# A change to a kernel

A Trainium2 kernel in raw Bass. Each change is traced through the code before it is run; then its result is given, and at the end why.

## The inputs

From the reference program:

~~~python
D_MODEL = 1024
BATCH = 1
SEQ = 512
DEPTH = 2
CHUNK = 64
N_MIXERS = 4
GROUP_WIDTH = D_MODEL // N_MIXERS
MIX_WIDTH = N_MIXERS * GROUP_WIDTH
GM_HEADS = 4
GM_HEAD_DIM = GROUP_WIDTH // GM_HEADS
GM_BLOCK = 128
MLA_HEADS = 4
MLA_NOPE_DIM = 64
MLA_ROPE_DIM = 32
MLA_QK_DIM = MLA_NOPE_DIM + MLA_ROPE_DIM
MLA_V_DIM = GROUP_WIDTH // MLA_HEADS
MLA_Q_RANK = 192
MLA_KV_RANK = 128
ROPE_THETA = 10000.0
ATTN_BLOCK = 128
S5_GROUP = 16
S5_GROUPS = GROUP_WIDTH // S5_GROUP
S5_STATE = 64
S5_DT_MIN = 1e-3
S5_DT_MAX = 1e-1
HG_HEADS = 4
HG_DK = GROUP_WIDTH // HG_HEADS
HG_DV = GROUP_WIDTH // HG_HEADS
D_FF = 2816
CONV_W = 3
DN_ALPHA = (2 * DEPTH) ** 0.25
DN_BETA = (8 * DEPTH) ** -0.25
ADA_SCALE = 0.25
IN_SIZES = (GROUP_WIDTH, GROUP_WIDTH, MLA_Q_RANK, MLA_KV_RANK, MLA_ROPE_DIM,
            GROUP_WIDTH, GROUP_WIDTH, GROUP_WIDTH, GROUP_WIDTH, GROUP_WIDTH)
IN_COLS = sum(IN_SIZES)
IN_SPLITS = tuple(sum(IN_SIZES[:i + 1]) for i in range(len(IN_SIZES) - 1))
~~~

The reference program's inputs, by name, type and shape:

~~~text
x: float32 [1, 512, 1024]
c: float32 [1, 1024]
ln_in_g: float32 [1024]
ln_in_b: float32 [1024]
hg_lb_logits: float32 [2, 256]
w_ada: float32 [2, 1024, 6144]
b_ada: float32 [2, 6144]
w_in: float32 [2, 1024, 2144]
gm_ln_g: float32 [2, 256]
gm_ln_b: float32 [2, 256]
gm_ws: float32 [2, 4, 128, 128]
gm_bs: float32 [2, 4, 128]
mla_q_norm: float32 [2, 192]
mla_kv_norm: float32 [2, 128]
mla_w_uq: float32 [2, 192, 384]
mla_w_ukv: float32 [2, 128, 512]
s5_a_re: float32 [2, 16, 64]
s5_a_im: float32 [2, 16, 64]
s5_b_re: float32 [2, 16, 64, 16]
s5_b_im: float32 [2, 16, 64, 16]
s5_c_re: float32 [2, 16, 16, 64]
s5_c_im: float32 [2, 16, 16, 64]
s5_d: float32 [2, 256]
s5_log_step: float32 [2, 16]
s5_w_glu: float32 [2, 256, 256]
s5_b_glu: float32 [2, 256]
hg_norm_g: float32 [2, 256]
merge_g: float32 [2, 1024]
w_out: float32 [2, 1024, 1024]
ln1_g: float32 [2, 1024]
ln1_b: float32 [2, 1024]
w_up: float32 [2, 1024, 5632]
conv_w: float32 [2, 3, 5632]
conv_b: float32 [2, 5632]
w_down: float32 [2, 2816, 1024]
ln2_g: float32 [2, 1024]
ln2_b: float32 [2, 1024]
~~~

## The kernel

This version passes the check below. Parts that the changes do not touch are left out, as marked.

~~~python
from contextlib import ExitStack
import concourse.bass as bass
from concourse import mybir
F32 = mybir.dt.float32
F32R = mybir.dt.float32r
I32 = mybir.dt.int32
ALU = mybir.AluOpType
ACT = mybir.ActivationFunctionType
AX_X = mybir.AxisListType.X
P = 128
D = 1024
T = 512
L = 2
KD = D // P
NB = T // P
CHUNK = 64
NCH = T // CHUNK
GW = 256
CT = GW // P
QR = 192
QH = QR // 2
ROPE = 32
NOPE = 64
QK = NOPE + ROPE
HEADS = 4
HD = 64
ST = 8
# ... lines 28 to 31 left out
SCALE = float(QK) ** -0.5
LEVELS = [32, 16, 8, 4, 2, 1]
NEG = -1.0e30
# ... lines 35 to 41 left out
RING = 4
AHEAD = RING - 1
SLOT = KD * P
# ... lines 45 to 50 left out
MOD_L = 48
MOD_PRE = MOD_BODY = L * MOD_L // (L + 1)
MOD_EARLY = 8
ARING = 2
assert MOD_PRE * (L + 1) == L * MOD_L and MOD_PRE % ARING == 0
DOWN_DONE = [KD - 1] + list(range(KD - 1))
# ... lines 57 to 64 stand in the diff
      ("s5_are", CT * 64), ("s5_aim", CT * 64), ("s5_ls", CT * 64), ("s5_bre", CT * 64), ("s5_bim", CT * 64),
      ("s5_cre", ST * 16), ("s5_cim", ST * 16), ("s5_sre", ST), ("s5_sim", ST), ("s5_sls", ST),
      ("s5_d", CT), ("w_glu", CT * GW), ("b_glu", CT), ("hg_lb", CT * L), ("hg_sel", CT * L), ("hg_g", CT),
      ("merge", KD), ("ln1_g", KD), ("ln1_b", KD)]
# ... lines 69 to 80 left out
def trunk(nc, x, consts, c_row, par_a, par_b, w_ada, w_in, w_out, w_up, w_down, out):
    ctx = ExitStack()
    with ctx:
        def sb(name, shape, dt=F32):
            return ctx.enter_context(nc.sbuf_tensor(name, shape, dt))
        banks = [ctx.enter_context(nc.psum_tensor(f"bank{i}", [P, T], F32)) for i in range(8)]
# ... lines 87 to 90 left out
        xa = sb("xa", [P, KD, T])
        hm, hm_r = twins("hm", [P, KD, T])
        ym, ym_r = twins("ym", [P, KD, T])
        ring, ring_r = twins("ring", [P, RING, SLOT])
        ada = sb("ada", [P, ARING, D])
# ... lines 96 to 106 left out
        st = sb("st", [P, 64])
        small = sb("small", [P, 96])
        scr, scr_r = twins("scr", [P, SCRATCH])
        idle = sb("idle", [P, 128])
        taken = [0]
        def carve(n, at=None):
            a = taken[0] if at is None else at
            if at is None:
                taken[0] += n
            assert a + n <= SCRATCH, a + n
            return scr[:, a:a + n]
        def tiles(ap, n, w=T):
            return ap.rearrange("p (n w) -> p n w", w=w)
        sg = tiles(carve(CT * T), CT)
        qt = tiles(carve(CT * T), CT)
# ... lines 122 to 124 left out
        kro = tiles(carve(2 * T), 2)
        avt = tiles(carve(NB * GW), NB, GW)
        tab0 = taken[0]
        cos_t = tiles(carve(ST * T), ST)
        sin_t = tiles(carve(ST * T), ST)
        tab1 = taken[0]
# ... lines 131 to 142 stand in the diff
        gg = tiles(carve(2 * T), 2)
        pout = tiles(carve(4 * T), 4)
        hh = tiles(carve(2 * T), 2)
        kc = tiles(carve(CT * T, s50), CT)
# ... lines 147 to 154 stand in the diff
        dg = tiles(carve(2 * T), 2)
        yh = tiles(scr_r[:, 0:KD * T], KD)
        wh0 = KF * T
        wh = tiles(scr_r[:, wh0:wh0 + RING * SLOT], RING, SLOT)
        hf = tiles(carve(KF * T, 0), KF)
        cv0 = wh0 + RING * SLOT
        cv = tiles(carve(6 * T, cv0), 6)
# ... lines 162 to 170 stand in the diff
        ada_in = [ctx.enter_context(nc.semaphore(f"ada_in{i}")) for i in range(ARING)]
        landed = [ctx.enter_context(nc.semaphore(f"landed{i}")) for i in range(RING)]
        S = {
            **sems("const_in", "para_in", "parb_in", "x_in", "chunk_used", "c_in", "layer_done", "mixers_done", "out_done"),
            **sems("dve_chain", "act_chain", "pool_chain"),
            **sems("silu_ready", "ada_used", "mod_ready", "ln_par", "ln_sq", "ln_stat", "ln_var", "ln_sd",
# ... lines 177 to 183 left out
            **sems("q_mm", "q_out", "k_mm", "k_out", "v_mm", "v_out", "sc_mm", "sc_max", "sc_exp", "sc_norm", "pt_mm", "pt_out",
# ... lines 185 to 195 left out
        def c_f(name, a=0, n=None):
            o, w = CF_AT[name]
            return cf[:, o + a:o + (w if n is None else a + n)]
        ident = c_f("ident")
# ... lines 200 to 205 stand in the diff
            carried[0] += 1
            return idle[:, carried[0] - 1:carried[0]]
        def wait_apart(eng, s, value):
            eng.wait_ge(s, value)
            carry[eng]()
        class Chain:
            def __init__(self, eng, s, per_layer):
                self.eng, self.s, self.per, self.l, self.n, self.base = eng, s, per_layer, 0, 0, 0
            def post(self, ins):
                self.n += 1
                ins.then_inc(self.s, 1)
                return ins
            def settle(self):
                self.eng.wait_ge(self.s, self.l * self.per + (self.base + self.n))
            def settle_apart(self):
                wait_apart(self.eng, self.s, self.l * self.per + (self.base + self.n))
            def link(self, ins):
                self.post(ins)
                self.settle()
            def layer(self, l):
                self.base, self.n, self.l = self.base + self.n, 0, l
            def close(self, ins):
                assert self.per > self.n, self.n
                ins.then_inc(self.s, self.per - self.n)
        @block.sync
        def _(sp):
# ... lines 232 to 245 stand in the diff
                def load(n):
                    kind, j = ORDER[n]
                    sp.wait_ge(S["chunk_used"], l * NVIRT + (n + 1))
                    src = {"win": w_in, "out": w_out, "up": w_up, "down": w_down}[kind]
                    sp.dma_start(ring[:, n % RING, :], src[l, j]).then_inc(landed[n % RING], 16)
                for n in range(FIRST_UP):
                    load(n)
                    if n == 4:
                        sp.wait_ge(S["layer_done"], l + 1)
                        sp.dma_start(pb[:, :], par_b[l]).then_inc(S["parb_in"], 16)
                    for i in mods_after(n):
                        sp.wait_ge(S["ada_used"], l * MOD_BODY + (MOD_PRE + i - ARING + 1))
                        sp.dma_start(ada[:, i % ARING, :], w_ada[l + 1, i]).then_inc(ada_in[i % ARING], 16)
                used0 = sp.snap(l * NVIRT + (FIRST_UP + 1))
                with sp.Fori(0, NP2) as i:
                    used = sp.snap(used0 + i * 4)
                    need = [used] + [sp.snap(used + r) for r in range(1, 4)]
                    for r in range(4):
                        n = FIRST_UP + r
                        sp.wait_ge(S["chunk_used"], need[r])
                        sp.dma_start(ring[:, n % RING, :], w_up[l, i * 4 + r]).then_inc(landed[n % RING], 16)
                for n in range(FIRST_DOWN, NCHUNK):
                    load(n)
            sp.wait_ge(S["ln_x"], (2 * L + 1) * KD)
            sp.dma_start(out, xa[:, :, :]).then_inc(S["out_done"], 16)
            sp.wait_ge(S["out_done"], 16)
        @block.tensor
        def _(pe):
            mm = nc.tensor.matmul
            carry[pe] = lambda: mm(banks[7][:, 63:64], ones, ones[:, 0:1], start=True, stop=True)
            def chunk(l, n):
                need = l * (16 * SLOT_TOTAL[n % RING]) + 16 * (n // RING + 1)
                pe.wait_ge(landed[n % RING], need)
# ... lines 279 to 306 left out
            mm(banks[7][:, 63:64], ones, ones[:, 0:1], start=True, stop=True).then_inc(S["chunk_used"], RING - 1)
# ... lines 308 to 310 left out
            with pe.Fori(0, L) as l:
                for k in range(KD):
                    pe.wait_ge(S["h_ready"], (2 * l) * KD + (k + 1))
                def s5_b(t):
# ... lines 315 to 317 left out
                    else:
                        pe.wait_ge(S["s5_pin"], l * ST + t)
                    c, q = t // 4, t % 4
                    rows = slice(32 * q, 32 * q + 32)
# ... lines 322 to 325 left out
                def s5_c(t):
                    pe.wait_ge(S["s5_h"], l * ST + (t + 1))
                    c, q = t // 4, t % 4
                    rows = slice(32 * q, 32 * q + 32)
# ... lines 330 to 379 left out
                for c in range(CT):
                    if c:
                        pe.wait_ge(S["hg_s"], l * CT + 1)
                    for par in range(2):
                        rows = slice(64 * par, 64 * par + 64)
# ... lines 385 to 388 left out
                step = 0
                for lv in range(len(LEVELS) + 1):
                    for c in range(CT):
                        if lv < len(LEVELS):
                            pe.wait_ge(S["hg_lqk"], l * (2 * len(LEVELS)) + step + 1)
                        if step == 0:
                            pe.wait_ge(S["s5_gate"], l + 1)
                        if step >= 2:
                            pe.wait_ge(S["hg_lcp"], l * 14 + step - 1)
                        for hp in range(2):
# ... lines 399 to 406 stand in the diff
                pe.wait_ge(S["hg_lcp"], l * 14 + 14)
                pe.wait_ge(S["hg_s"], l * CT + CT)
                for c in range(CT):
                    for n in range(1, NCH):
                        mm(banks[4 + c][:, n * 64:(n + 1) * 64], sbd[:, c * NCH + n, :], qe[:, c, n * 64:(n + 1) * 64],
# ... lines 412 to 441 left out
                for h in range(HEADS):
                    if h == 0:
                        pe.wait_ge(S["hg_done"], l + 1)
                    if h >= 2:
                        pe.wait_ge(S["q_out"], l * HEADS + h - 1)
# ... lines 447 to 453 left out
                for h in range(HEADS):
                    if h >= 2:
                        pe.wait_ge(S["k_out"], l * HEADS + h - 1)
                    mm(banks[4 + h % 2][0:NOPE, :], wkv[:, h * NOPE:(h + 1) * NOPE], ckv[:, 0, :], start=True, stop=True)\
                        .then_inc(S["k_mm"], 1)
                for b in range(NB):
                    if b == 1:
                        pe.wait_ge(S["k_out"], l * HEADS + HEADS)
# ... lines 462 to 464 left out
                    mm(bank[:, 0:GW], ckv[:, 0, b * P:(b + 1) * P], wkv[:, GW:2 * GW], start=True, stop=True)\
                        .then_inc(S["v_mm"], 1)
                def scores(i):
                    h, b = i // NB, i % NB
                    if i == 0:
# ... lines 470 to 480 stand in the diff
                    pe.wait_ge(S["sc_norm"], l * 16 + i + 1)
# ... lines 482 to 488 stand in the diff
                    h, b = i // NB, i % NB
                    pe.wait_ge(S["pt_out"], l * 16 + i + 1)
                    for k in range(b + 1):
                        last = mm(banks[4 + h // 2][64 * (h % 2):64 * (h % 2) + 64, b * P:(b + 1) * P],
# ... lines 493 to 505 stand in the diff
                    for hp in range(2):
                        for b in range(NB):
                            h = 2 * c + hp
                            last = mm(banks[2 + c][64 * hp:64 * hp + 64, b * P:(b + 1) * P],
# ... lines 510 to 515 left out
                for g in range(4):
                    pe.wait_ge(S["r_diag"], l * 7 + 4 + g)
                    mm(banks[g][:, :], ones, dg[:, g % 2, :], start=True, stop=True).then_inc(S["r_bcast"], 1)
# ... lines 519 to 570 left out
                mm(banks[7][:, 63:64], ones, ones[:, 0:1], start=True, stop=True).then_inc(S["chunk_used"], NVIRT - NCHUNK)
# ... lines 572 to 575 left out
        def _(v):
# ... lines 577 to 579 left out
            def norm(n):
# ... lines 581 to 596 left out
                for k in range(KD):
                    ch.post(V.tensor_tensor(xa[:, k, :], xa[:, k, :], banks[0][:, :], ALU.mult))
                ch.settle()
# ... lines 600 to 616 stand in the diff
            def rows_rstd(n_stat, n_sd, cols, width, inv_n, eps, dst):
                v.wait_ge(S["r_stat"], n_stat)
                V.tensor_scalar(st[:, dst:dst + width], banks[7][:, cols:cols + width], inv_n, eps, ALU.mult, ALU.add)\
# ... lines 620 to 622 left out
            def diagonals(r, cols, last_inc):
                for b in range(NB):
                    ins = V.tensor_scalar(dg[:, r, b * P:(b + 1) * P], ident, st[:, cols[b]:cols[b] + 1], None, ALU.mult)
                if last_inc:
                    ins.then_inc(S["r_diag"], 1)
# ... lines 628 to 643 stand in the diff
                v.wait_ge(S["para_in"], 16 * l + 16)
                W = lambda i: sp_[:, i * P:(i + 1) * P]
                are, aim = p_a("s5_are"), p_a("s5_aim")
# ... lines 647 to 702 left out
                for j in range(L):
                    ins = V.tensor_tensor(small[:, 46 + 2 * j:48 + 2 * j], lg[:, :, j], small[:, 44:46], ALU.subtract)
                ins.then_inc(S["s5_par"], 1)
                def s5_in(t):
                    v.wait_ge(S["s5_b"], l * ST + t + 1)
                    v.wait_ge(S["s5_tab"], l * ST + t + 1)
                    if t:
                        v.wait_ge(S["s5_bp"], l * ST + t)
# ... lines 711 to 715 left out
                def s5_out(t):
                    v.wait_ge(S["s5_bp"], l * ST + t + 1)
                    if t:
                        v.wait_ge(S["s5_h"], l * ST + t)
# ... lines 720 to 728 left out
                def s5_skip(c):
                    v.wait_ge(S["s5_c"], l * ST + 4 * c + 4)
                    V.scalar_tensor_tensor(ym[:, 4 + c, :], ym[:, 4 + c, :], p_a("s5_d", c, 1), banks[4 + c][:, :],
                                           ALU.mult, ALU.add).then_inc(S["s5_y"], 1)
                for i in range(MOD_EARLY):
# ... lines 734 to 744 stand in the diff
                ch.post(V.tensor_tensor(mod[:, 16:40], mods[:, bass.ds(l * MOD_L + 16, 24)], c_f("b_ada")[:, bass.ds(l * MOD_L + 16, 24)], ALU.add))
                ch.post(V.tensor_tensor(g2p[:, :], mods[:, bass.ds(l * MOD_L + 40, 8)], c_f("b_ada")[:, bass.ds(l * MOD_L + 40, 8)], ALU.add))
                ch.settle()
# ... lines 748 to 773 left out
                for c in range(CT):
                    b3 = bc[:, c, :].rearrange("p (n t) -> p n t", t=CHUNK)
                    ins = V.tensor_tensor(sg[:, c, :].rearrange("p (n t) -> p n t", t=CHUNK),
# ... lines 777 to 784 left out
                V.tensor_tensor(ke[:, 1, :], ke[:, 1, :], kc[:, 1, :], ALU.mult).then_inc(S["hg_ke"], 1)
# ... lines 786 to 789 left out
                for c in range(CT):
                    ins = V.tensor_tensor(ym[:, 4 + c, :], ym[:, 4 + c, :], pout[:, c, :], ALU.mult)
                    ins.then_inc(S["s5_done"], 1)
                v.wait_ge(S["hg_zero"], l + 1)
                for c in range(CT):
                    v.wait_ge(S["hg_u"], l * CT + c + 1)
                    for n in range(1, NCH):
                        src_bank = banks[4 + (n - 1) % 2]
                        b = (n - 1) // 2
                        for hp in range(2):
# ... lines 800 to 804 left out
                            else:
                                ins = V.scalar_tensor_tensor(new, sbd[r, c * NCH + n - 1, 64 * hp:64 * hp + 64],
                                                             dec[r, c, n - 1:n], add, ALU.mult, ALU.add)
# ... lines 808 to 847 stand in the diff
                        diagonals(hp, [24 + 8 * c + 2 * b + hp for b in range(NB)], hp == 1)
                    v.wait_ge(S["r_bcast"], l * 9 + 2 * c + 2)
                for c in range(CT):
                    ch.post(V.scalar_tensor_tensor(ym[:, 6 + c, :], ym[:, 6 + c, :], p_a("hg_g", c, 1), banks[c][:, :],
# ... lines 852 to 855 left out
                V.tensor_tensor(ym[:, 7, :], ym[:, 7, :], banks[5][:, :], ALU.mult).then_inc(S["hg_done"], 1)
# ... lines 857 to 859 left out
                V.tensor_scalar(st[:, 44:48], banks[7][:, 76:80], 1.0 / P, 1e-6, ALU.mult, ALU.add).then_inc(S["r_var"], 1)
# ... lines 861 to 877 left out
                for h in range(HEADS):
                    v.wait_ge(S["q_mm"], l * HEADS + h + 1)
                    ch.post(V.tensor_tensor(qh[0:QK, h, :], banks[2 * (h % 2)][0:QK, :], c_f("rope_c")[0:QK, :], ALU.mult))
                    ch.post(V.tensor_tensor(ptt[NOPE:QK, h % 2, :], banks[2 * (h % 2) + 1][NOPE:QK, :],
                                            c_f("rope_s")[NOPE:QK, :], ALU.mult))
# ... lines 883 to 900 stand in the diff
                        softmax_max(i)
                    if i:
                        softmax_norm(i - 1)
                v.wait_ge(S["proj_out"], l * NPROJ + AV1 + 1)
                bn = small[:, 0:24].rearrange("p (b s) -> p b s", b=NB)
                ag = small[:, 24:32].rearrange("p (b s) -> p b s", b=NB)
                v.wait_ge(S["s5_h"], l * ST + ST)
# ... lines 908 to 913 left out
                V.tensor_scalar(st[:, 56:60], ag[:, :, 1], 1e-5, None, ALU.add).then_inc(S["gm_var"], 1)
# ... lines 915 to 923 left out
                for b in range(NB):
                    ins = V.tensor_tensor(avt[:, b, :], avt[:, b, :], p_a("gm_b"), ALU.add)
                ins.then_inc(S["gm_vn"], 1)
                v.wait_ge(S["gm_mm"], l + 1)
                for c in range(CT):
                    for b in range(NB):
                        cols = slice(b * P, (b + 1) * P)
# ... lines 931 to 933 left out
                for c in range(CT):
                    ins = V.tensor_tensor(ym[:, c, :], ym[:, c, :], kc[:, c, :], ALU.mult)
# ... lines 936 to 954 left out
                V.memset(small[:, 90:91], 0.0).then_inc(S["mixers_done"], 1)
# ... lines 956 to 985 left out
                def inner_low(half, tile, need):
                    v.wait_ge(S["f_hi"], need)
                    V.tensor_tensor(hs[:, 2 + half, :], tile, hs[:, half, :].bitcast(F32), ALU.subtract).then_inc(S["f_lo"], 1)
# ... lines 989 to 999 left out
                V.memset(small[:, 94:95], 0.0).then_inc(S["layer_done"], 1)
                ch.close(V.memset(idle_col(), 0.0))
        @block.scalar
        def _(a):
# ... lines 1004 to 1006 left out
            def norm_square(before, n, k):
                if before is not None:
                    a.wait_ge(S["resid"], before + (n + 1))
                A(hm[:, k, :], xa[:, k, :], ACT.Square).then_inc(S["ln_sq"], 1)
            def norm(n):
                a.wait_ge(S["ln_var"], n)
                A(st[:, 8:12], st[:, 8:12], ACT.Sqrt).then_inc(S["ln_sd"], 1)
# ... lines 1014 to 1021 left out
            a.wait_ge(S["x_in"], 16)
# ... lines 1023 to 1025 left out
            def weights_high(l, q):
                n = FIRST_OUT + q
                a.wait_ge(landed[n % RING], l * (16 * SLOT_TOTAL[n % RING]) + 16 * (n // RING + 1))
                A(wh[:, n % RING, :], ring[:, n % RING, :], ACT.Identity).then_inc(S["w_hi"], 1)
            with a.Fori(0, L) as l:
# ... lines 1031 to 1036 stand in the diff
                A(W(5), W(1), ACT.Exp)
                A(small[:, 32:40], small[:, 0:8], ACT.Exp)
                A(W(6), W(4), ACT.Sin, scale=-TWO_PI, bias=c_f("half_pi"))
                A(W(7), W(3), ACT.Sin, scale=-TWO_PI).then_inc(S["s5_trig"], 1)
                def turning(t):
                    a.wait_ge(S["s5_turn"], l * ST + t + 1)
                    ch.link(A(cos_t[:, t, :], sin_t[:, t, :], ACT.Abs))
                    A(sin_t[:, t, :], sin_t[:, t, :], ACT.Sin, scale=-TWO_PI)
                    A(cos_t[:, t, :], cos_t[:, t, :], ACT.Sin, scale=-TWO_PI, bias=c_f("half_pi")).then_inc(S["s5_tab"], 1)
                for j in range(NPROJ):
# ... lines 1047 to 1049 left out
                    if j == ST // 2:
                        a.wait_ge(S["s5_par"], l + 1)
                        A(small[:, 46:50], small[:, 46:50], ACT.Exp).then_inc(S["s5_ang"], 1)
# ... lines 1053 to 1055 left out
                    if j in (U0, U1):
                        A(ym[:, 4 + j - U0, :], bank[:, :], ACT.Identity).then_inc(S["proj_out"], 1)
                    elif j in (F0, F1):
                        A(sg[:, j - F0, :], bank[:, :], ACT.Sigmoid).then_inc(S["proj_out"], 1)
                    elif j in (Q0, Q1):
                        A(qt[:, j - Q0, :], bank[:, :], ACT.Identity).then_inc(S["proj_out"], 1)
                    elif j in (I0, I1):
                        A(vtok[:, :, (j - I0) * P:(j - I0 + 1) * P], tok, ACT.Identity).then_inc(S["proj_out"], 1)
                    elif j in (G0, G1):
                        A(ym[:, 6 + j - G0, :], bank[:, :], ACT.Sigmoid).then_inc(S["proj_out"], 1)
                    elif j == CKV:
                        A(ckv[:, 0, :], bank[:, :], ACT.Identity).then_inc(S["proj_out"], 1)
                    elif j in (CQ0, CQ1):
                        A(cq[0:QH, j - CQ0, :], bank[0:QH, :], ACT.Identity)
                        A(kro[NOPE:QK, j - CQ0, :], banks[6][NOPE:QK, :], ACT.Identity).then_inc(S["proj_out"], 1)
                    elif j in (AV0, AV1):
                        A(avt[:, :, (j - AV0) * P:(j - AV0 + 1) * P], tok, ACT.Gelu_apprx_tanh).then_inc(S["proj_out"], 1)
                    else:
                        A(ym[:, j - AU0, :], bank[:, :], ACT.Gelu_apprx_tanh).then_inc(S["proj_out"], 1)
                for c in range(CT):
                    a.wait_ge(S["s5_y"], l * CT + c + 1)
                    A(ym[:, 4 + c, :], ym[:, 4 + c, :], ACT.Gelu_apprx_tanh).then_inc(S["s5_gelu"], 1)
                a.wait_ge(S["s5_glu"], l + 1)
                A(pout[:, 0, :], banks[0][:, :], ACT.Sigmoid, bias=p_a("b_glu", 0, 1))
                A(pout[:, 1, :], banks[1][:, :], ACT.Sigmoid, bias=p_a("b_glu", 1, 1)).then_inc(S["s5_gate"], 1)
                a.wait_ge(S["hg_f"], l * CT + CT)
                A(sg[:, 0, :], bc[:, 0, :], ACT.Ln)
                A(sg[:, 1, :], bc[:, 1, :], ACT.Ln).then_inc(S["hg_lnf"], 1)
                a.wait_ge(S["hg_arg"], l * CT + CT)
                for c in range(CT):
                    A(ke[:, c, :], sg[:, c, :], ACT.Exp)
                A(qe[:, 0, :], bc[:, 0, :], ACT.Exp)
                A(qe[:, 1, :], bc[:, 1, :], ACT.Exp).then_inc(S["hg_exp"], 1)
                a.wait_ge(S["hg_ktr"], l + 1)
                A(ketok[:, 0, :], banks[2][:, :], ACT.Identity)
# ... lines 1091 to 1097 stand in the diff
                a.wait_ge(S["r_var"], l * 3 + 1)
                A(st[:, 24:40], st[:, 24:40], ACT.Sqrt).then_inc(S["r_sd"], 1)
                a.wait_ge(S["r_stat"], l * 3 + 1)
# ... lines 1101 to 1104 left out
                A(st[:, 40:48], st[:, 40:48], ACT.Sqrt).then_inc(S["r_sd"], 1)
                for h in range(HEADS):
                    a.wait_ge(S["k_mm"], l * HEADS + h + 1)
                    A(kt[0:NOPE, h, :], banks[4 + h % 2][0:NOPE, :], ACT.Identity).then_inc(S["k_out"], 1)
# ... lines 1109 to 1133 stand in the diff
                a.wait_ge(S["gm_var"], l + 1)
                A(st[:, 56:60], st[:, 56:60], ACT.Sqrt).then_inc(S["gm_sd"], 1)
                a.wait_ge(S["mla_done"], l * CT + CT)
                a.wait_ge(S["s5_done"], l * CT + CT)
# ... lines 1138 to 1142 left out
                A(hm[:, 1, :], ym[:, 1, :], ACT.Square).then_inc(S["r_sq"], 1)
                a.wait_ge(S["r_var"], l * 3 + 3)
                A(st[:, 24:40], st[:, 24:40], ACT.Sqrt).then_inc(S["r_sd"], 1)
                for q in range(AHEAD):
                    weights_high(l, q)
                for k in range(KD):
                    a.wait_ge(S["y_out"], l * KD + (k + 1))
                    A(yh[:, k, :], ym[:, k, :], ACT.Identity).then_inc(S["y_hi"], 1)
# ... lines 1151 to 1155 left out
                with a.Fori(0, NP2) as i:
                    for r in range(4):
# ... lines 1158 to 1160 left out
                        A(cv[:, r, :], banks[2 + r][:, :], ACT.Identity, scale=pb[:, bass.ds(m * 3 + (o + 2), 1)],
                          bias=pb[:, bass.ds(m + ob, 1)]).then_inc(S["up_tap"], 1)
# ... lines 1163 to 1166 left out
                        a.wait_ge(landed[n % RING], l * (16 * SLOT_TOTAL[n % RING]) + i * 16 + 16 * (n // RING + 1))
                        A(wh[:, n % RING, :], ring[:, n % RING, :], ACT.Identity).then_inc(S["w_hi"], 1)
# ... lines 1169 to 1176 left out
                with a.Fori(0, KF // 4 - 1) as i:
                    for r in range(4):
# ... lines 1179 to 1181 left out
                        a.wait_ge(landed[n % RING], l * (16 * SLOT_TOTAL[n % RING]) + i * 16 + 16 * (n // RING + 1))
                        A(wh[:, n % RING, :], ring[:, n % RING, :], ACT.Identity).then_inc(S["w_hi"], 1)
# ... lines 1184 to 1193 left out
        def _(g):
# ... lines 1195 to 1205 left out
            with g.Fori(0, L) as l:
                ch.layer(l)
                wait_apart(g, S["ada_used"], l * MOD_L + 2 * KD)
# ... lines 1209 to 1215 left out
                for t in range(ST):
# ... lines 1217 to 1221 left out
                    G.tensor_tensor(sin_t[:, t, :], sin_t[:, t, :], cos_t[:, t, :], ALU.subtract).then_inc(S["s5_turn"], 1)
                def add_in(t):
                    g.wait_ge(S["s5_pin"], l * ST + (t + 1))
                    if t:
                        g.wait_ge(S["s5_pout"], l * ST + t)
                    G.tensor_tensor(bp[:, 0, :], pin[:, 0, :], pin[:, 1, :], ALU.add)
                    G.tensor_tensor(bp[:, 1, :], pin[:, 2, :], pin[:, 3, :], ALU.subtract).then_inc(S["s5_bp"], 1)
                def add_out(t):
                    g.wait_ge(S["s5_pout"], l * ST + (t + 1))
                    if t:
                        g.wait_ge(S["s5_c"], l * ST + t)
# ... lines 1233 to 1255 left out
def kernel(**inputs):
# ... lines 1257 to 1260 left out
    def cols(v):
# ... lines 1262 to 1319 left out
    const = {
# ... lines 1321 to 1323 left out
        "mask_q": np.tile(p < CHUNK, (P, 1)), "mask_k": np.tile(np.where(p >= CHUNK, NEG, 0.0), (P, 1)),
# ... lines 1325 to 1329 left out
    const.update(b_ada=cols(a["b_ada"].reshape(-1)), lng=cols(a["ln_in_g"]), lnb=cols(a["ln_in_b"]))
# ... lines 1331 to 1350 left out
~~~

## The check

Each version is built for the chip and then run in the instruction-level simulator with its race detector on. The run must end, and the outputs must be finite and agree with the reference within bounds. A version can fail by a data race, a semaphore race, a deadlock, NaN or inf, wrong values, a read of memory that it has not written, or a refusal by the build. The simulator fills memory that was never written with NaN and refuses most reads of bytes that still belong to an earlier tile. The race detector takes semaphore waits and drains, with what follows from them, as order. Queue order serves between TensorE's matmuls and transposes, except in the row-tile case below; on another engine it does not order a compute instruction's write after an earlier compute instruction's read, whatever the distance. It also counts as data races, when nothing orders them, two engines on one PSUM bank and 32-partition quadrant, reads included; two matmuls from different row tiles of one tiling mode into one bank and quadrant; and two Pool instructions in which different Q7 cores both read or both write the same 16 partitions, the cores being counted from each operand's start partition. A wait on an engine's compute instruction covers its earlier compute instructions. Most reads of SBUF or PSUM bytes last written under another tensor's name are refused, padding included.

## Change 1, to the kernel above

~~~diff
--- before.py
+++ after.py
@@ -57,8 +57,8 @@
 def mods_after(j):
     if j < MOD_EARLY // 2:
         return range(2 * j, 2 * j + 2)
-    if 6 <= j < 6 + ST:
-        return range(MOD_EARLY + 3 * (j - 6), MOD_EARLY + 3 * (j - 5))
+    if 5 <= j < 5 + ST:
+        return range(MOD_EARLY + 3 * (j - 5), MOD_EARLY + 3 * (j - 4))
     return range(0)
 PA = [("gm_g", GW), ("gm_b", GW), ("gm_ws", HEADS * P), ("gm_bs", CT * P),
       ("q_norm", 2), ("kv_norm", 1), ("w_uq", 2 * HEADS * QK), ("w_uqs", 2 * HEADS * ROPE), ("w_ukv", 2 * GW),
@@ -131,12 +131,12 @@
         att = tiles(carve(HEADS * T, tab0), HEADS)
         sbd = tiles(carve(CT * NCH * P, tab0 + HEADS * T), CT * NCH, P)
         ketok = tiles(carve(CT * T, tab0 + HEADS * T + CT * NCH * P), CT)
-        ee = tiles(carve(2 * T, tab0 + HEADS * T + CT * NCH * P + CT * T), 2)
+        ee = tiles(carve(4 * T, tab0 + HEADS * T + CT * NCH * P + CT * T), 4)
         qh = tiles(carve(HEADS * T, tab0), HEADS)
         kt = tiles(carve(HEADS * T, tab0 + HEADS * T), HEADS)
         vb = tiles(carve(NB * GW, tab0 + 2 * HEADS * T), NB, GW)
         ptt = tiles(carve(2 * T, tab0 + 2 * HEADS * T + NB * GW), 2)
-        assert tab0 + HEADS * T + CT * NCH * P + CT * T + 2 * T <= tab1
+        assert tab0 + HEADS * T + CT * NCH * P + CT * T + 4 * T <= tab1
         s50 = taken[0]
         pin = tiles(carve(4 * T), 4)
         bp = tiles(carve(2 * T), 2)
@@ -147,8 +147,8 @@
         bc = tiles(carve(CT * T, s50 + CT * T), CT)
         ke = tiles(carve(CT * T, s50 + 2 * CT * T), CT)
         qe = tiles(carve(CT * T, s50 + 3 * CT * T), CT)
-        pp = tiles(carve(2 * T, s50 + 8 * T), 2)
-        qk2 = tiles(carve(2 * T, s50 + 12 * T), 2)
+        pp = tiles(carve(3 * T, s50 + 8 * T), 3)
+        qk2 = tiles(carve(4 * T, s50 + 10 * T), 4)
         bd = carve(2 * CT * P).rearrange("p (r c n) -> p r c n", r=2, n=P)
         cbd = carve(2 * ST * 32).rearrange("p (r s n) -> p r s n", r=2, n=32)
         sp_ = carve(12 * P, s50 + 6 * T)
@@ -162,9 +162,12 @@
         hs0 = cv0 + 6 * T
         hs = tiles(scr_r[:, hs0:hs0 + 4 * T], 4)
         assert hs0 + 4 * T <= taken[0] - 2 * T and taken[0] == SCRATCH
-        early = [ym[:, 2 * i:2 * i + 2, :].rearrange("p a t -> p (a t)") for i in range(KD // 2)]
+        early = [ring[:, i, :] for i in range(RING)]
+        early += [ym[:, 2 * i:2 * i + 2, :].rearrange("p a t -> p (a t)") for i in range(KD // 2)]
         early += [scr[:, i * D:(i + 1) * D] for i in range((SCRATCH - 2 * T) // D)]
-        early = early[:MOD_PRE - 2 * ARING]
+        early += [ada[:, i, :] for i in range(ARING)]
+        assert len(early) >= MOD_PRE and SLOT == D
+        early = early[-MOD_PRE:]
         early_in = [ctx.enter_context(nc.semaphore(f"early_in{i}")) for i in range(len(early))]
         def sems(*names):
             return {n: ctx.enter_context(nc.semaphore(n)) for n in names}
@@ -200,6 +203,7 @@
         ones = c_f("ones")
         level_mask = c_f("levels").bitcast(I32).rearrange("p (v t) -> p v t", t=P)
         block = ctx.enter_context(nc.Block())
+        sc_banks = [banks[0], banks[1], banks[6]]
         carry = {}
         carried = [0]
         def idle_col():
@@ -232,14 +236,10 @@
             sp.dma_start(silu_c[:, :], c_row).then_inc(S["c_in"], 16)
             sp.dma_start(cf[:, :], consts).then_inc(S["const_in"], 16)
             for i in range(MOD_PRE):
-                if i < len(early):
-                    sp.dma_start(early[i], w_ada[0, i]).then_inc(early_in[i], 16)
-                    if i == 3:
-                        sp.dma_start(xa[:, :, :], x).then_inc(S["x_in"], 16)
-                    continue
-                if i >= len(early) + ARING:
-                    sp.wait_ge(S["ada_used"], i - ARING + 1)
-                sp.dma_start(ada[:, i % ARING, :], w_ada[0, i]).then_inc(ada_in[i % ARING], 16)
+                sp.dma_start(early[i], w_ada[0, i]).then_inc(early_in[i], 16)
+                if i == 1:
+                    sp.dma_start(xa[:, :, :], x).then_inc(S["x_in"], 16)
+            sp.wait_ge(S["ada_used"], RING)
             with sp.Fori(0, L) as l:
                 sp.wait_ge(S["mixers_done"], l + 1)
                 sp.dma_start(pa[:, :], par_a[l]).then_inc(S["para_in"], 16)
@@ -399,8 +399,8 @@
                             rows = slice(64 * hp, 64 * hp + 64)
                             for b in range(NB):
                                 cols = slice(b * P, (b + 1) * P)
-                                left = qk2[rows, c, cols] if lv < len(LEVELS) else kc[rows, c, cols]
-                                right = qk2[rows, c, cols] if lv < len(LEVELS) else qt[rows, c, cols]
+                                left = qk2[rows, 2 * (lv % 2) + c, cols] if lv < len(LEVELS) else kc[rows, c, cols]
+                                right = qk2[rows, 2 * (lv % 2) + c, cols] if lv < len(LEVELS) else qt[rows, c, cols]
                                 last = mm(banks[2 * (step % 2) + hp][:, cols], left, right, start=True, stop=True)
                         last.then_inc(S["hg_lmm"], 1)
                         step += 1
@@ -470,11 +470,11 @@
                         pe.wait_ge(S["q_out"], l * HEADS + HEADS)
                         pe.wait_ge(S["v_out"], l * NB + NB)
                         pe.wait_ge(S["k_out"], l * HEADS + HEADS)
-                    if i >= 2:
-                        pe.wait_ge(S["sc_exp"], l * 16 + i - 1)
-                    mm(banks[i % 2][:, 0:(b + 1) * P], qh[0:QK, h, b * P:(b + 1) * P], kt[0:QK, h, 0:(b + 1) * P],
+                    if i >= 3:
+                        pe.wait_ge(S["sc_exp"], l * 16 + i - 2)
+                    mm(sc_banks[i % 3][:, 0:(b + 1) * P], qh[0:QK, h, b * P:(b + 1) * P], kt[0:QK, h, 0:(b + 1) * P],
                        start=True, stop=False, skip_group_check=True)
-                    mm(banks[i % 2][:, b * P:(b + 1) * P], c_f("mask_q")[0:1, :], c_f("mask_k")[0:1, :], start=False,
+                    mm(sc_banks[i % 3][:, b * P:(b + 1) * P], c_f("mask_q")[0:1, :], c_f("mask_k")[0:1, :], start=False,
                        stop=True, skip_group_check=True).then_inc(S["sc_mm"], 1)
                 def turn(i):
                     b = i % NB
@@ -482,7 +482,7 @@
                     if i >= 2:
                         pe.wait_ge(S["pt_out"], l * 16 + i - 1)
                     for k in range(b + 1):
-                        last = nc.tensor.transpose(banks[2 + i % 2][:, k * P:(k + 1) * P], pp[:, i % 2, k * P:(k + 1) * P],
+                        last = nc.tensor.transpose(banks[2 + i % 2][:, k * P:(k + 1) * P], pp[:, i % 3, k * P:(k + 1) * P],
                                                    ident)
                     last.then_inc(S["pt_mm"], 1)
                 def values(i):
@@ -493,13 +493,13 @@
                                   vb[:, k, h * HD:(h + 1) * HD], ptt[:, i % 2, k * P:(k + 1) * P],
                                   start=(k == 0), stop=(k == b))
                     last.then_inc(S["pv_mm"], 1)
-                for i in range(16 + 2):
+                for i in range(16 + 3):
                     if i < 16:
                         scores(i)
-                    if 1 <= i < 17:
-                        turn(i - 1)
-                    if i >= 2:
-                        values(i - 2)
+                    if 2 <= i < 18:
+                        turn(i - 2)
+                    if i >= 3:
+                        values(i - 3)
                 pe.wait_ge(S["gm_vn"], l + 1)
                 wsT = p_a("gm_ws").rearrange("p (h i) -> p h i", i=P)
                 for c in range(CT):
@@ -600,17 +600,12 @@
                 for k in range(KD):
                     V.tensor_tensor(xa[:, k, :], xa[:, k, :], banks[1][:, :], ALU.subtract).then_inc(S["ln_normed"], 1)
             def modulation(f, dst):
-                slot = f % ARING
-                if f < len(early):
-                    w = early[f]
-                    v.wait_ge(early_in[f], 16)
-                else:
-                    w = ada[:, slot, :]
-                    v.wait_ge(ada_in[slot], 16 * ((f - len(early)) // ARING + 1))
+                w = early[f]
+                v.wait_ge(early_in[f], 16)
                 V.scalar_tensor_tensor(w, w, 1.0, silu_c[:, :], ALU.mult, ALU.mult, accum_out=dst).then_inc(S["ada_used"], 1)
             def modulation_body(l, i):
                 slot = i % ARING
-                v.wait_ge(ada_in[slot], l * (16 * MOD_BODY // ARING) + 16 * ((MOD_PRE - len(early) + i) // ARING + 1))
+                v.wait_ge(ada_in[slot], l * (16 * MOD_BODY // ARING) + 16 * (i // ARING + 1))
                 V.scalar_tensor_tensor(ada[:, slot, :], ada[:, slot, :], 1.0, silu_c[:, :], ALU.mult, ALU.mult,
                                        accum_out=mods[:, bass.ds(l * MOD_BODY + (MOD_PRE + i), 1)])\
                     .then_inc(S["ada_used"], 1)
@@ -628,16 +623,16 @@
             v.wait_ge(S["const_in"], 16)
             V.tensor_scalar(ga[:, :, :], c_f("lng", 0, 2 * KD).rearrange("p (a b) -> p a b", a=2), ALPHA, None, ALU.mult)\
                 .then_inc(S["ln_par"], 1)
+            V.memset(small[:, 90:91], 0.0).then_inc(S["mixers_done"], 1)
+            V.memset(small[:, 91:92], 0.0).then_inc(S["layer_done"], 1)
             v.wait_ge(S["silu_ready"], 1)
-            for i in range(2 * KD):
+            for i in range(MOD_PRE - KD):
                 modulation(i, mods[:, i:i + 1])
             norm(1)
-            for i in range(2 * KD, MOD_PRE):
+            for i in range(MOD_PRE - KD, MOD_PRE):
                 modulation(i, mods[:, i:i + 1])
             V.memset(small[:, 88:89], 0.0).then_inc(S["up_conv"], 4)
             V.memset(small[:, 89:90], 0.0).then_inc(S["up_h"], 2)
-            V.memset(small[:, 90:91], 0.0).then_inc(S["mixers_done"], 1)
-            V.memset(small[:, 91:92], 0.0).then_inc(S["layer_done"], 1)
             with v.Fori(0, L) as l:
                 ch.layer(l)
                 v.wait_ge(S["ln_x"], (2 * l + 1) * KD)
@@ -734,11 +729,13 @@
                     modulation_body(l, i)
                 for t in range(ST + 1):
                     if t < ST:
+                        modulation_body(l, MOD_EARLY + 3 * t)
                         s5_in(t)
-                        for i in range(3):
-                            modulation_body(l, MOD_EARLY + 3 * t + i)
+                        modulation_body(l, MOD_EARLY + 3 * t + 1)
                     if t:
                         s5_out(t - 1)
+                    if t < ST:
+                        modulation_body(l, MOD_EARLY + 3 * t + 2)
                 s5_skip(0)
                 s5_skip(1)
                 v.wait_ge(S["ada_used"], l * MOD_BODY + (MOD_PRE + MOD_BODY))
@@ -808,40 +805,49 @@
                         if n < NCH - 1:
                             ch.link(ins)
                     ins.then_inc(S["hg_s"], 1)
-                step = 0
-                for lv in range(len(LEVELS) + 1):
+                def level_exponents(lv):
+                    w = LEVELS[lv]
                     for c in range(CT):
-                        if lv < len(LEVELS):
-                            w = LEVELS[lv]
-                            idx = l * 12 + 2 * lv + c
-                            b4 = bc[:, c, :].rearrange("p (n t) -> p n t", t=2 * w)
-                            e4 = ee[:, c, :].rearrange("p (n t) -> p n t", t=2 * w)
-                            ref = b4[:, :, w - 1:w].to_broadcast([P, T // (2 * w), w])
-                            ch.post(V.tensor_tensor(e4[:, :, 0:w], ref, b4[:, :, 0:w], ALU.subtract))
-                            ch.settle()
-                            V.tensor_tensor(e4[:, :, w:2 * w], b4[:, :, w:2 * w], ref, ALU.subtract).then_inc(S["hg_larg"], 1)
+                        if lv >= 2:
+                            v.wait_ge(S["hg_lqk"], l * 12 + 2 * (lv - 2) + c + 1)
+                        b4 = bc[:, c, :].rearrange("p (n t) -> p n t", t=2 * w)
+                        e4 = ee[:, 2 * (lv % 2) + c, :].rearrange("p (n t) -> p n t", t=2 * w)
+                        ref = b4[:, :, w - 1:w].to_broadcast([P, T // (2 * w), w])
+                        ch.post(V.tensor_tensor(e4[:, :, 0:w], ref, b4[:, :, 0:w], ALU.subtract))
+                        ch.settle()
+                        V.tensor_tensor(e4[:, :, w:2 * w], b4[:, :, w:2 * w], ref, ALU.subtract).then_inc(S["hg_larg"], 1)
+                def level_operands(lv):
+                    w = LEVELS[lv]
                     for c in range(CT):
-                        if lv < len(LEVELS):
-                            w = LEVELS[lv]
-                            e4 = ee[:, c, :].rearrange("p (n t) -> p n t", t=2 * w)
-                            q4 = qk2[:, c, :].rearrange("p (n t) -> p n t", t=2 * w)
-                            v.wait_ge(S["hg_lexp"], l * 12 + 2 * lv + c + 1)
-                            if lv:
-                                v.wait_ge(S["hg_lmm"], l * 14 + 2 * (lv - 1) + c + 1)
-                            ch.post(V.tensor_tensor(q4[:, :, 0:w], e4[:, :, 0:w],
-                                                    kc[:, c, :].rearrange("p (n t) -> p n t", t=2 * w)[:, :, 0:w], ALU.mult))
-                            ch.settle()
-                            V.tensor_tensor(q4[:, :, w:2 * w], e4[:, :, w:2 * w],
-                                            qt[:, c, :].rearrange("p (n t) -> p n t", t=2 * w)[:, :, w:2 * w],
-                                            ALU.mult).then_inc(S["hg_lqk"], 1)
+                        e4 = ee[:, 2 * (lv % 2) + c, :].rearrange("p (n t) -> p n t", t=2 * w)
+                        q4 = qk2[:, 2 * (lv % 2) + c, :].rearrange("p (n t) -> p n t", t=2 * w)
+                        v.wait_ge(S["hg_lexp"], l * 12 + 2 * lv + c + 1)
+                        if lv >= 2:
+                            v.wait_ge(S["hg_lmm"], l * 14 + 2 * (lv - 2) + c + 1)
+                        ch.post(V.tensor_tensor(q4[:, :, 0:w], e4[:, :, 0:w],
+                                                kc[:, c, :].rearrange("p (n t) -> p n t", t=2 * w)[:, :, 0:w], ALU.mult))
+                        ch.settle()
+                        V.tensor_tensor(q4[:, :, w:2 * w], e4[:, :, w:2 * w],
+                                        qt[:, c, :].rearrange("p (n t) -> p n t", t=2 * w)[:, :, w:2 * w],
+                                        ALU.mult).then_inc(S["hg_lqk"], 1)
+                def level_take(lv):
                     for c in range(CT):
+                        step = 2 * lv + c
                         wait_apart(v, S["hg_lmm"], l * 14 + step + 1)
                         for hp in range(2):
                             a3 = att[:, 2 * c + hp, :].rearrange("p (b t) -> p b t", t=P)
                             ins = V.copy_predicated(a3, level_mask[:, lv:lv + 1, :].to_broadcast([P, NB, P]),
                                                     banks[2 * (step % 2) + hp][:, :].rearrange("p (b t) -> p b t", t=P))
                         ins.then_inc(S["hg_lcp"], 1)
-                        step += 1
+                level_exponents(0)
+                for lv in range(len(LEVELS) + 1):
+                    if lv + 1 < len(LEVELS):
+                        level_exponents(lv + 1)
+                    if lv < len(LEVELS):
+                        level_operands(lv)
+                    if lv:
+                        level_take(lv - 1)
+                level_take(len(LEVELS))
                 rows_rstd(l * 3 + 1, l * 3 + 1, 80, 16, 1.0 / HD, 1e-6, 24)
                 for c in range(CT):
                     for hp in range(2):
@@ -883,18 +889,20 @@
                     ch.settle()
                     V.tensor_tensor(qh[NOPE:QK, h, :], qh[NOPE:QK, h, :], ptt[NOPE:QK, h % 2, :], ALU.add)\
                         .then_inc(S["q_out"], 1)
+                row_max, neg_max, row_sum, inv_sum = (small[:, 72 + 3 * q:75 + 3 * q] for q in range(4))
                 def softmax_max(i):
-                    b = i % NB
+                    b, q = i % NB, i % 3
                     v.wait_ge(S["sc_mm"], l * 16 + i + 1)
-                    ch.link(V.tensor_reduce(st[:, 48 + i % 2:49 + i % 2], banks[i % 2][:, 0:(b + 1) * P], AX_X, ALU.max))
-                    if i >= 2:
-                        v.wait_ge(S["sc_exp"], l * 16 + i - 1)
-                    V.tensor_scalar(st[:, 50 + i % 2:51 + i % 2], st[:, 48 + i % 2:49 + i % 2], -SCALE, None, ALU.mult).then_inc(S["sc_max"], 1)
+                    ch.link(V.tensor_reduce(row_max[:, q:q + 1], sc_banks[q][:, 0:(b + 1) * P], AX_X, ALU.max))
+                    if i >= 3:
+                        v.wait_ge(S["sc_exp"], l * 16 + i - 2)
+                    V.tensor_scalar(neg_max[:, q:q + 1], row_max[:, q:q + 1], -SCALE, None, ALU.mult)\
+                        .then_inc(S["sc_max"], 1)
                 def softmax_norm(i):
-                    b = i % NB
+                    b, q = i % NB, i % 3
                     v.wait_ge(S["sc_exp"], l * 16 + i + 1)
-                    ch.link(V.reciprocal(st[:, 54 + i % 2:55 + i % 2], st[:, 52 + i % 2:53 + i % 2]))
-                    V.tensor_scalar(pp[:, i % 2, 0:(b + 1) * P], pp[:, i % 2, 0:(b + 1) * P], st[:, 54 + i % 2:55 + i % 2],
+                    ch.link(V.reciprocal(inv_sum[:, q:q + 1], row_sum[:, q:q + 1]))
+                    V.tensor_scalar(pp[:, q, 0:(b + 1) * P], pp[:, q, 0:(b + 1) * P], inv_sum[:, q:q + 1],
                                     None, ALU.mult).then_inc(S["sc_norm"], 1)
                 for i in range(17):
                     if i < 16:
@@ -1031,6 +1039,7 @@
                 ch.layer(l)
                 W = lambda i: sp_[:, i * P:(i + 1) * P]
                 a.wait_ge(S["para_in"], 16 * l + 16)
+                a.wait_ge(S["ada_used"], l * MOD_BODY + MOD_PRE)
                 A(W(0), p_a("s5_ls"), ACT.Exp)
                 A(small[:, 24:32], p_a("s5_sls"), ACT.Exp).then_inc(S["s5_ang"], 1)
                 a.wait_ge(S["s5_ang"], 3 * l + 2)
@@ -1091,7 +1100,7 @@
                 A(ketok[:, 1, :], banks[3][:, :], ACT.Identity).then_inc(S["hg_ktok"], 1)
                 for s in range(2 * len(LEVELS)):
                     a.wait_ge(S["hg_larg"], l * 12 + s + 1)
-                    A(ee[:, s % 2, :], ee[:, s % 2, :], ACT.Exp).then_inc(S["hg_lexp"], 1)
+                    A(ee[:, s % 4, :], ee[:, s % 4, :], ACT.Exp).then_inc(S["hg_lexp"], 1)
                 a.wait_ge(S["hg_omm"], l + 1)
                 A(ke[:, 0, :], banks[4][:, :], ACT.Square)
                 A(ke[:, 1, :], banks[5][:, :], ACT.Square).then_inc(S["hg_osq"], 1)
@@ -1109,25 +1118,26 @@
                 for b in range(NB):
                     a.wait_ge(S["v_mm"], l * NB + b + 1)
                     A(vb[:, b, :], (banks[6] if b % 2 == 0 else banks[4])[:, 0:GW], ACT.Identity).then_inc(S["v_out"], 1)
+                neg_max, row_sum = small[:, 75:78], small[:, 78:81]
                 def soft_exp(i):
-                    b = i % NB
+                    b, q = i % NB, i % 3
                     a.wait_ge(S["sc_max"], l * 16 + i + 1)
-                    if i >= 2:
-                        a.wait_ge(S["pt_mm"], l * 16 + i - 1)
-                        a.wait_ge(S["sc_norm"], l * 16 + i - 1)
-                    A(pp[:, i % 2, 0:(b + 1) * P], banks[i % 2][:, 0:(b + 1) * P], ACT.Exp, scale=SCALE,
-                      bias=st[:, 50 + i % 2:51 + i % 2], accum_out=st[:, 52 + i % 2:53 + i % 2]).then_inc(S["sc_exp"], 1)
+                    if i >= 3:
+                        a.wait_ge(S["pt_mm"], l * 16 + i - 2)
+                        a.wait_ge(S["sc_norm"], l * 16 + i - 2)
+                    A(pp[:, q, 0:(b + 1) * P], sc_banks[q][:, 0:(b + 1) * P], ACT.Exp, scale=SCALE,
+                      bias=neg_max[:, q:q + 1], accum_out=row_sum[:, q:q + 1]).then_inc(S["sc_exp"], 1)
                 def turned(i):
                     b = i % NB
                     a.wait_ge(S["pt_mm"], l * 16 + i + 1)
                     if i >= 2:
                         a.wait_ge(S["pv_mm"], l * 16 + i - 1)
                     A(ptt[:, i % 2, 0:(b + 1) * P], banks[2 + i % 2][:, 0:(b + 1) * P], ACT.Identity).then_inc(S["pt_out"], 1)
-                for i in range(17):
+                for i in range(18):
                     if i < 16:
                         soft_exp(i)
-                    if i:
-                        turned(i - 1)
+                    if i >= 2:
+                        turned(i - 2)
                 a.wait_ge(S["pv_mm"], l * 16 + 16)
                 for c in range(CT):
                     A(ym[:, 2 + c, :], banks[4 + c][:, :], ACT.Identity).then_inc(S["mla_done"], 1)
~~~

### Trace

1. Hunks in order.
 - `mods_after`: the second group of body loads starts after chunk 5 instead of 6.
 - `ee` goes from 2 to 4 tiles, with its assert.
 - `pp` goes to 3 tiles; `qk2` to 4 tiles, based at `s50 + 10 * T`.
 - `early` gains four `ring` slots in front and two `ada` slots at the end, trimmed to the last 32.
 - `sc_banks` = banks 0, 1, 6.
 - SP prologue: 32 unconditional loads, x at i == 1, then a wait on `ada_used` for `RING`.
 - PE levels: `qk2` index `2 * (lv % 2) + c`. PE scores: three banks, turn lags by 2, values by 3.
 - DVE: modulation simplified; `mixers_done`/`layer_done` seeds moved up; `norm(1)` after 24 modulations; body modulations spread around `s5_in`/`s5_out`; level loop pipelined; softmax statistics in `small[:, 72:84]`.
 - ACT: a new `ada_used` wait, `ee[:, s % 4]`, and softmax on three slots.

2. Body modulation counts. MOD_PRE = MOD_BODY = 32. j = 0..3 gives i = 0..7, j = 5 gives 8..10, j = 12 gives 29..31, so all 32 are covered. SP waits `ada_used` for `l*32 + 32 + i - 1`. At i = 0 this is 31, meaning early 30, which is `ada[:, 0]`, is consumed; at i = 1 it is 32. `ada_in` now receives nothing in the prologue, and DVE waits for `l*256 + 16*(i//2 + 1)`: 16 for i = 0, 256 for i = 31, 272 for i = 0 of layer 1. These agree.

3. Can SP block a chunk that DVE needs? After chunk 5+t, SP needs mods through 8+3t. That mod now stands before `s5_in(t)` and after `s5_in(t-1)` and `s5_out(t-2)`. So after chunk 6, `s5_in(0)` is needed. In the old order, chunk 6 issued i = 8..10, needing mod 8, which followed `s5_in(0)`. The chunk needed for each `s5_in` is unchanged, and `s5_out` matches as well. No new cycle.

4. Early space. From the printed carves plus three omitted ones (lines 122 to 124, plausibly 5T), SCRATCH comes to about 47T, so `(SCRATCH - 2T)//D` = 22 and the list is 4+4+22+2 = 32. The exact total rests on omitted lines. If it is exact, ring slots are indices 0..3, and `sp.wait_ge(S["ada_used"], RING)` orders their in-place DVE use before chunk loads overwrite them. If the list is longer, fewer ring slots are used and the wait remains sufficient. The names stay `ring` throughout, so no foreign-name read arises. Semaphores grow by a handful; the total cannot be formed.

5. Seeds moved up. `para_in` previously implied that all modulations had ended; now it does not. ACT gets `a.wait_ge(S["ada_used"], l * MOD_BODY + MOD_PRE)`: 32, then 64, both reachable (the prologue posts 32, layer 0 posts 32 more). This covers ACT's writes of `W(0)`, `ym`, `sg` and `qt` over early tiles. The wait at l = 0 needs `norm(1)`, which uses ACT's prologue, before the loop, so there is no cycle.

6. DVE's own writes over early tiles: does queue order stand in for a wait? `norm(1)` covers modulations 0..23 through `ln_x`. Modulations 24..29 read `scr` from about 32T to 44T, which includes `sp_` at about 35T. DVE's first `sp_` write sits in omitted lines 647 to 702. ACT posts `s5_ang` only after `ada_used` 32, and DVE must take `W(0)` from ACT before the step-size products, so a DVE wait on that post restores the order. Where exactly that wait stands is omitted.
 Pool's table writes of `sin_t`/`cos_t` fall in early indices up to about 22, before `norm(1)`. Pool's omitted lines cannot be judged further.

7. `ee` region. 4T + 4T + 2T + 4T = 14T <= 16T, so the assert holds. The new slots lie on `sin_t[4]`, `sin_t[5]`. Their last DVE reads precede `s5_pout`, which Pool awaits, then `s5_h`, PE's `s5_c`, and DVE's wait in `s5_skip`; the order holds. `kt`, `vb`, `ptt` end at 12T and do not meet the new slots.

8. `qk2` region. Tiles 0, 1 lie on `pout[2]`, `pout[3]`; tiles 2, 3 on `hh`. The gating multiply reads only `pout[:, c, :]` with c < 2, at s50+8T to 10T, so it is clear of `qk2`. `pout[2:4]` is read by Pool before `s5_h`, covered as in step 7. `pp` slot 2 shares bytes with `qk2` tile 0: ACT writes it after `sc_max`, behind `sc_mm`, behind PE's level matmuls. Closed.

9. Level loop by hand.
 - DVE order: exponents 0, 1, operands 0; exponents 2, operands 1, take 0; exponents 3, operands 2, take 1; ... operands 5, take 4; take 5; take 6.
 - exponents(2), c = 0 waits `hg_lqk` 1, posted by operands(0). exponents(5) waits 7, 8, posted by operands(3).
 - operands(2) waits `hg_lmm` 1, 2, which are PE steps 0 and 1 and need no copy. operands(5) waits 7, 8.
 - PE step 2 waits `hg_lcp` 1 (take 0), after operands(1); take 1 needs steps 2, 3. Nothing blocks.
 - ACT's `s % 4` equals `2*(lv % 2) + c`. Successive writes of `att` are ordered: step s runs on PE only after `hg_lcp` s-1, and DVE waits for its `hg_lmm`.
 The number of `ch.post` calls is the same, so `per` still fits.

10. Softmax slots, j = i-3. scores(3) waits `sc_exp` 1. `neg_max` waits `sc_exp` i-2. ACT waits `pt_mm` and `sc_norm` i-2 before overwriting `pp` and `row_sum`. `row_max` is rewritten after `sc_mm(i)`, which follows `sc_exp(j)` and hence `sc_max(j)`. `inv_sum` is rewritten after `sc_exp(i)`, which followed `sc_norm(j)`. All closed.

11. Softmax progress. PE trip 2: scores 2, turn 0 needs `sc_norm` 1. DVE trip 1 gives it after max 1. PE trip 4: turn 2 needs `pt_out` 1 and `sc_norm` 3; values 1 needs `pt_out` 2, from ACT trip 3. ACT trip 4: soft_exp 4 needs `pt_mm` 2, turned 2 needs `pv_mm` 1; both posted in PE trip 3. Ends: PE turn 15 at 17, values 15 at 18; ACT turned 15 at 17. It completes.

12. Bank 6. Its earlier V matmul results are read by ACT before `v_out`, and scores(0) waits `l * NB + NB`. Within softmax, ACT reads a bank only after DVE's `sc_max`, and PE rewrites only after `sc_exp`. PE's later matmuls follow values(15), whose `pt_out` covers ACT's last read of bank 6. The Trainium skill's PSUM page says any two engines on one bank and quadrant collide, reads included; the chain above separates them.

13. `small[:, 72:84]` is inside 96 columns; DVE and ACT slices agree (75:78, 78:81). Printed uses are 0:50 and 88 onward; uses in omitted lines are not visible.

14. Weighing. No printed line shows a fault. The riskiest access is DVE's and ACT's `sp_` writing over late early tiles, now that `para_in` no longer implies them. ACT's new `ada_used` wait closes its side and, through `s5_ang`, probably DVE's. Should it fail, a data race there is the likeliest form. The forecast is a pass.

Verdict before the run: it passes the check (chance of passing: 77 in 100).

### Result

The version passed the check.

## Why change 1 passed

A near version failed with a data race:

~~~text
RaceCondition: Single-core race (core 0)
WRITE(scr) without proper synchronization with prior op WRITE(scr) which is DVE instruction #60, but this WRITE is only synchronized with DVE instructions through #58.
[cut]
~~~

From that version to this one:

~~~diff
--- before.py
+++ after.py
@@ -1040,4 +1040,5 @@
                 W = lambda i: sp_[:, i * P:(i + 1) * P]
                 a.wait_ge(S["para_in"], 16 * l + 16)
+                a.wait_ge(S["ada_used"], l * MOD_BODY + MOD_PRE)
                 A(W(0), p_a("s5_ls"), ACT.Exp)
                 A(small[:, 24:32], p_a("s5_sls"), ACT.Exp).then_inc(S["s5_ang"], 1)
~~~

The change moves the `mixers_done` seed ahead of the modulations. SP waits for that semaphore before loading `pa`, so `para_in` no longer shows that the prologue modulations have ended. Modulations 24 to 31 run after `norm(1)` and write in place, some of them in `scr`.

ACT's first loop write, `A(W(0), p_a("s5_ls"), ACT.Exp)`, goes to `sp_`, carved from `scr` at `s50 + 6 * T`. The line that orders it is `a.wait_ge(S["ada_used"], l * MOD_BODY + MOD_PRE)`: 32 at l = 0, reached only when every prologue modulation has posted.

The near version lacks exactly this line, and its run reports a `scr` write unsynchronised with DVE instruction #60, ordered only through #58. The message names neither the writer nor #60's source line; the pair is likely ACT's `W(0)` exponential and a late modulation's in-place write. The added wait on ACT is the only difference, and with it the report is gone.

The deciding rule comes from the code and the check: another engine's write needs a wait that covers the DVE write, and `para_in` had ceased to be one. Earlier, the seeds stood after the last modulation and protected the same lines.

On a chip. No chip run of this version is shown, and a pass in the simulator leaves that open.

The trace in hindsight. The forecast was right. Steps 5 and 6 decided it: they tie the moved seeds to the lost order and the new ACT wait to its return, and step 14 names this access as the riskiest. One clause of step 3 is false: `s5_out` does not match the old order. After chunk 6 + t SP now needs body modulation 11 + 3t, which stands after `s5_out(t - 1)`; before, it needed 8 + 3t, which stood after `s5_out(t - 2)`. The new order is one `s5_out` tighter, and the pass shows that it made no deadlock. Recounted: the waits 32 and 64, `ada_used` 31 for the first body load, 14T for `ee`, and `scr` from 32T to 44T for modulations 24 to 29 all agree, given the guessed total.

Step 4's 47T rests on omitted carves. Step 6 leaves the placement of DVE's wait and Pool's lines to omitted code, and step 13 the omitted uses of `small`. The pass settles these for the simulator, but not which omitted lines do it.

To carry over. When a seed increment is moved earlier to start a load sooner, list what waits on that load had ordered implicitly, and check that each engine writing the reused buffers still has a wait, direct or through another engine's post, or an explicit drain, that covers the work the seed used to follow.
